# A change to a kernel

A Trainium2 kernel in raw Bass. Each change is traced through the code before it is run; then its result is given, and at the end why.

## The inputs

From the reference program:

~~~python
D_MODEL = 1024
BATCH = 1
SEQ = 512
DEPTH = 2
N_A_LAYERS = DEPTH // 2
N_B_LAYERS = DEPTH - N_A_LAYERS
EPS = 1e-5
N_MOD = 9
D_FF = 2816
FFN_HALF = 0.5
SSM_EXPAND = 2
D_INNER = SSM_EXPAND * D_MODEL
SSM_HEADDIM = 64
SSM_HEADS = D_INNER // SSM_HEADDIM
SSM_GROUPS = 8
SSM_STATE = 128
CONV_WIDTH = 4
CHUNK = 128
CONV_DIM = D_INNER + 2 * SSM_GROUPS * SSM_STATE
IN_PROJ_DIM = D_INNER + CONV_DIM + SSM_HEADS
ATT_HEADS = 16
KV_HEADS = 4
HEAD_DIM = 64
WINDOW = 128
kernel_name = "yoco_mamba2_swa_sink_macaron_adaln"
_drawn_inputs = setup_inputs
def setup_inputs(seed: int = 0) -> dict:
    key = jax.random.key(seed)
    ks = jax.random.split(key, 32)
    f32 = jnp.float32
    nrm = lambda k, shape, s: jax.random.normal(k, shape, f32) * s
    D = D_MODEL
    dt0 = jnp.exp(jax.random.uniform(ks[10], (N_A_LAYERS, SSM_HEADS), f32,
                                     np.log(1e-3), np.log(1e-1)))
    dt_bias = dt0 + jnp.log(-jnp.expm1(-dt0))
    return {
        "x": nrm(ks[0], (BATCH, SEQ, D), 1.0),
        "c": nrm(ks[1], (BATCH, D), 1.0),
        "ffn_norm_w": 1.0 + nrm(ks[2], (DEPTH, 2, D), 0.02),
        "ffn_w_gu": nrm(ks[3], (DEPTH, 2, D, 2 * D_FF), D ** -0.5),
        "ffn_w_down": nrm(ks[4], (DEPTH, 2, D_FF, D), D_FF ** -0.5),
        "mod_w": nrm(ks[5], (DEPTH, D, N_MOD * D), 0.5 * D ** -0.5),
        "mod_b": nrm(ks[6], (DEPTH, N_MOD * D), 0.02),
        "mix_norm_w": 1.0 + nrm(ks[7], (DEPTH, D), 0.02),
        "ssm_w_in": nrm(ks[8], (N_A_LAYERS, D, IN_PROJ_DIM), D ** -0.5),
        "ssm_conv_w": nrm(ks[9], (N_A_LAYERS, CONV_WIDTH, CONV_DIM), CONV_WIDTH ** -0.5),
        "ssm_conv_b": nrm(ks[11], (N_A_LAYERS, CONV_DIM), 0.02),
        "ssm_dt_bias": dt_bias,
        "ssm_a_log": jnp.log(jax.random.uniform(ks[12], (N_A_LAYERS, SSM_HEADS), f32, 1.0, 16.0)),
        "ssm_d": 1.0 + nrm(ks[13], (N_A_LAYERS, SSM_HEADS), 0.1),
        "ssm_norm_w": 1.0 + nrm(ks[14], (N_A_LAYERS, D_INNER), 0.02),
        "ssm_w_out": nrm(ks[15], (N_A_LAYERS, D_INNER, D), D_INNER ** -0.5),
        "kv_norm_w": 1.0 + nrm(ks[16], (D,), 0.02),
        "kv_mod_w": nrm(ks[17], (D, 2 * D), 0.5 * D ** -0.5),
        "kv_mod_b": nrm(ks[18], (2 * D,), 0.02),
        "w_kv": nrm(ks[19], (D, 2 * KV_HEADS * HEAD_DIM), D ** -0.5),
        "b_kv": nrm(ks[20], (2 * KV_HEADS * HEAD_DIM,), 0.02),
        "attn_w_q": nrm(ks[21], (N_B_LAYERS, D, ATT_HEADS * HEAD_DIM), D ** -0.5),
        "attn_b_q": nrm(ks[22], (N_B_LAYERS, ATT_HEADS * HEAD_DIM), 0.02),
        "attn_sinks": nrm(ks[23], (N_B_LAYERS, ATT_HEADS), 0.5),
        "attn_w_o": nrm(ks[24], (N_B_LAYERS, ATT_HEADS * HEAD_DIM, D), (ATT_HEADS * HEAD_DIM) ** -0.5),
        "attn_b_o": nrm(ks[25], (N_B_LAYERS, D), 0.02),
        "final_norm_w": 1.0 + nrm(ks[26], (D,), 0.02),
    }
def setup_inputs(seed=0):
    import zlib
    import numpy as np
    out = dict(_drawn_inputs(seed))
    spreads = {}
    factors = {'ffn_norm_w': 8.0,
     'mix_norm_w': 6.58,
     'ssm_conv_b': 21.217,
     'ssm_d': 200.0,
     'ssm_norm_w': 26.613,
     'kv_norm_w': 21.356,
     'kv_mod_b': 8.0,
     'b_kv': 64.0,
     'attn_b_q': 8.0,
     'attn_sinks': 200.0,
     'attn_b_o': 64.0,
     'final_norm_w': 23.397}
    for name, (base, spread) in spreads.items():
        noise = np.random.default_rng([zlib.crc32(name.encode()), seed]).standard_normal(out[name].shape)
        drawn = base * np.exp(spread * noise) if base else spread * noise
        out[name] = __import__('jax').numpy.asarray(drawn.astype(out[name].dtype))
    for name, factor in factors.items():
        out[name] = (out[name] * factor).astype(out[name].dtype)
    return out
~~~

## The kernel

This version passes the check below. Parts that the changes do not touch are left out, as marked.

~~~python
from contextlib import ExitStack
import concourse.bass as bass
from concourse import mybir
F32 = mybir.dt.float32
F32R = mybir.dt.float32r
ALU = mybir.AluOpType
ACT = mybir.ActivationFunctionType
AX = mybir.AxisListType
P = 128
D = 1024
T = 512
DT = D // P
FF = 2816
FT = FF // P
DIN = 2048
HEADS, GROUPS, HPG, HDIM = 32, 8, 4, 64
NCH = T // P
KV, QH = 4, 16
EPS = 1e-5
MASKED = -3.0e38
RING = 4
ONE = 1
SLAB = 8 * P
GU_SLABS = 2 * FT
DOWN_SPJ = 3
FFN_SLABS = GU_SLABS + DOWN_SPJ * DT
IN_SLABS = 6 * GROUPS
OUT_SLABS = 2 * DT
KV_SLABS = 4
Q_SLABS = DT
O_SLABS = DT
S_FFN0 = 0
S_IN = S_FFN0 + FFN_SLABS
S_OUT = S_IN + IN_SLABS
S_FFN1 = S_OUT + OUT_SLABS
S_KV = S_FFN1 + FFN_SLABS
S_FFN2 = S_KV + KV_SLABS
S_Q = S_FFN2 + FFN_SLABS
S_O = S_Q + Q_SLABS
S_FFN3 = S_O + O_SLABS
SLABS = S_FFN3 + FFN_SLABS
(M_SH1A, M_SC1A, M_G1A, M_SHMA, M_SCMA, M_GMA, M_SH2A, M_SC2A, M_G2A, M_KVSH, M_KVSC,
 M_SH1B, M_SC1B, M_G1B, M_SHMB, M_SCMB, M_GMB, M_SH2B, M_SC2B, M_G2B) = range(20)
NMOD = 20
MOD_FIRST = 2
MOD_GU = GU_SLABS // 8
MOD_DOWN = 4
MOD_FFN = MOD_GU + MOD_DOWN
COLS = {}
# ... lines 50 to 55 left out
NCOLS = _at
SSM_CONV = GROUPS * 4 * 5
NSSM = SSM_CONV + 16 + 16
NROWS_S = 2 * HEADS
NROWS_A = KV * HDIM + QH
def trunk(nc, w_stream, w_mod, w_dt, x_in, cols_in, ssm_cols_in, ssm_rows_in, att_rows_in, out):
    ctx = ExitStack()
    with ctx:
        def sem(name):
            return ctx.enter_context(nc.semaphore(name))
        def sb(stack, name, shape, dt=F32):
            return stack.enter_context(nc.sbuf_tensor(name, shape, dt))
# ... lines 68 to 71 left out
        w_hi_sb = sb(ctx, "w_hi_sb", [P, RING, SLAB], F32R)
        w_lo_sb = sb(ctx, "w_lo_sb", [P, RING, SLAB], F32R)
        tmp = sb(ctx, "tmp", [P, 2, T])
# ... lines 75 to 84 left out
        def col(name):
            return cols[:, COLS[name][0]:COLS[name][1]]
        with ExitStack() as s:
            mod_raw = sb(s, "mod_raw", [P, 2, D])
            mod_acc = sb(s, "mod_acc", [P, D])
            a_hi = sb(s, "a_hi", [P, FT, T], F32R)
            a_lo = sb(s, "a_lo", [P, FT, T], F32R)
        with ExitStack() as s:
            sb(s, "gap0", [P, 3 * D])
# ... lines 94 to 117 left out
                after = sb(r, "after", [P, P])
            ta_hi = sb(s, "ta_hi", [P, HPG, P], F32R)
            ta_lo = sb(s, "ta_lo", [P, HPG, P], F32R)
            el = sb(s, "el", [P, HPG, P])
            ee = sumsq[:, :].rearrange("p (h l) -> p h l", h=HPG)
            gm_t = sb(s, "gm_t", [P, P])
            b_tok = sb(s, "b_tok", [P, P])
            x_pad = sb(s, "x_pad", [P, 2, 2, P])
            x_dec = sb(s, "x_dec", [P, HPG, HDIM])
            state = sb(s, "state", [P, 2, 2, P])
            chunk_dec = sb(s, "chunk_dec", [P, HPG])
        with ExitStack() as s:
            k_all = sb(s, "k_all", [P, 2, T])
            v_all = sb(s, "v_all", [P, NCH, KV * HDIM])
            att_rows = sb(s, "att_rows", [P, NROWS_A])
            with ExitStack() as r:
                sb(r, "gap", [P, 2 * D])
                hkv_hi = sb(r, "hkv_hi", [P, DT, T], F32R)
                hkv_lo = sb(r, "hkv_lo", [P, DT, T], F32R)
            q_all = sb(s, "q_all", [P, DT, T])
            q_cur = sb(s, "q_cur", [P, 2, T])
            k_pad = sb(s, "k_pad", [P, 2, P + T])
            v_pad = sb(s, "v_pad", [P, NCH, 2, P])
            o_hi = sb(s, "o_hi", [P, DT, T], F32R)
            o_lo = sb(s, "o_lo", [P, DT, T], F32R)
            probs = sb(s, "probs", [P, 3, 4, 2 * P])
            probs_t = sb(s, "probs_t", [P, 2, 4, P])
            mask = sb(s, "mask", [P, 2, 2, 2 * P])
            ident_a = sb(s, "ident_a", [P, P])
            bq8 = sb(s, "bq8", [P, DT])
            gb_o = sb(s, "gb_o", [P, DT])
            stat4 = sb(s, "stat4", [P, 3, 6, 4])
        bank = [ctx.enter_context(nc.psum_tensor(f"bank{i}", [P, T], F32)) for i in range(8)]
        raw_loaded = [sem(f"raw_loaded{i}") for i in range(RING)]
        w_hi, w_lo, slab_used = sem("w_hi"), sem("w_lo"), sem("slab_used")
        in_loaded, x_loaded, ssm_loaded, att_loaded = sem("in_loaded"), sem("x_loaded"), sem("ssm_loaded"), sem("att_loaded")
        consts, c_ready = sem("consts"), sem("c_ready")
        mod_loaded = [sem("mod_loaded0"), sem("mod_loaded1")]
        first_loaded = [sem(f"first_loaded{i}") for i in range(8 * MOD_FIRST)]
        first_sq_ready = sem("first_sq_ready")
        mod_step, mod_mm, mod_col = sem("mod_step"), sem("mod_mm"), sem("mod_col")
        col_step = sem("col_step")
        ss_step, sq_ready, x_ready, stat_done, rs_step = (
            sem("ss_step"), sem("sq_ready"), sem("x_ready"), sem("stat_done"), sem("rs_step"))
        t_ready, h_hi_ready, h_lo_ready = sem("t_ready"), sem("h_hi_ready"), sem("h_lo_ready")
        silu_done, a_ready, a_hi_ready, a_lo_ready = (
            sem("silu_done"), sem("a_ready"), sem("a_hi_ready"), sem("a_lo_ready"))
        out_ready, out_stored = sem("out_ready"), sem("out_stored")
        block = ctx.enter_context(nc.Block())
        def load_slab(sp, n, slot):
            sp.wait_ge(w_lo, n - RING + 1)
            sp.dma_start(raw[:, slot, :], w_stream[n]).then_inc(raw_loaded[slot], 16)
        def prep_hi(act, b4, l, width=SLAB):
            s = l % RING
            act.wait_ge(raw_loaded[s], 16 * (b4 + l // RING) + 16)
            act.wait_ge(slab_used, 4 * b4 + l + 1)
            nc.scalar.activation(w_hi_sb[:, s, 0:width], raw[:, s, 0:width], ACT.Copy).then_inc(w_hi, 1)
        def prep_lo(dve, b4, l, width=SLAB):
            s = l % RING
            dve.wait_ge(w_hi, 4 * b4 + l + 1)
            nc.vector.tensor_tensor(w_lo_sb[:, s, 0:width], raw[:, s, 0:width], w_hi_sb[:, s, 0:width],
                                    ALU.subtract).then_inc(w_lo, 1)
        def product3(ps, s_hi, s_lo, m_hi, m_lo, start, stop):
            nc.tensor.matmul(ps, s_hi, m_hi, start=start, stop=False)
            nc.tensor.matmul(ps, s_hi, m_lo, start=False, stop=False)
            return nc.tensor.matmul(ps, s_lo, m_hi, start=False, stop=stop)
        def use_slab(pe, b4, l, ps, m_hi, m_lo, k0=0, tiles=8, ktiles=8, ready=None):
            s = l % RING
            pe.wait_ge(w_lo, 4 * b4 + l + 1)
            for k in range(tiles):
                if ready is not None:
                    ready(k0 + k)
                w = slice(k * P, (k + 1) * P)
                mm = product3(ps, w_hi_sb[:, s, w], w_lo_sb[:, s, w], m_hi[:, k0 + k, :], m_lo[:, k0 + k, :],
                              k0 + k == 0, k0 + k == ktiles - 1)
            mm.then_inc(slab_used, 1)
        def use_pair(pe, b4, l, banks, m_hi, m_lo, ready=None):
            for k in range(8):
                if ready is not None:
                    ready(k)
                w = slice(k * P, (k + 1) * P)
                for q in range(2):
                    s = (l + q) % RING
                    if k == 0:
                        pe.wait_ge(w_lo, 4 * b4 + l + q + 1)
                    mm = product3(banks[q][:, :], w_hi_sb[:, s, w], w_lo_sb[:, s, w], m_hi[:, k, :], m_lo[:, k, :],
                                  k == 0, k == 7)
                    if k == 7:
                        mm.then_inc(slab_used, 1)
        def mod_block(dve, v, k, first=False):
            if first:
                dve.wait_ge(first_loaded[8 * v + k], 16)
                w = first_mod[:, 8 * v + k, :]
            else:
                dve.wait_ge(mod_loaded[k % 2], 16 * (4 * (v - MOD_FIRST) + k // 2) + 16)
                w = mod_raw[:, k % 2, :]
            if k == 0:
                if not first or v > 0:
                    dve.wait_ge(mod_mm, v)
                nc.vector.tensor_scalar(mod_acc[:, :], w, c_act[:, 0:1], None, ALU.mult).then_inc(mod_step, 1)
            else:
                dve.wait_ge(mod_step, 8 * v + k)
                nc.vector.scalar_tensor_tensor(mod_acc[:, :], w, c_act[:, k:k + 1], mod_acc[:, :],
                                               ALU.mult, ALU.add).then_inc(mod_step, 1)
        def mod_sum(pe, v, first=False):
            pe.wait_ge(mod_step, 8 * v + 8)
            if not first:
                pe.wait_ge(mod_col, v)
            for j in range(DT):
                mm = nc.tensor.matmul(bank[7][:, j:j + 1], mod_acc[:, j * P:(j + 1) * P], ones[:, 0:1],
                                      start=True, stop=True)
            mm.then_inc(mod_mm, 1)
        def mod_collect(dve, v):
            dve.wait_ge(mod_mm, v + 1)
            b = cols[:, COLS["modb"][0]:COLS["modb"][1]].rearrange("p (v j) -> p v j", j=DT)
            nc.vector.tensor_tensor(mod[:, v, :], bank[7][:, 0:DT], b[:, v, :], ALU.add).then_inc(mod_col, 1)
        def load_mod(sp, m, slot, first=False):
            if not first:
                sp.wait_ge(mod_step, m - 1)
            sp.dma_start(mod_raw[:, slot, :], w_mod[m]).then_inc(mod_loaded[slot], 16)
        def square(act, st, j):
            nc.scalar.activation(tmp[:, 0, :], x[:, j, :], ACT.Square).then_inc(sq_ready, 1)
        def clear_sum(dve):
            nc.vector.memset(sumsq[:, :], 0.0)
            nc.vector.memset(tmp[:, 0, :], 0.0).then_inc(ss_step, 1)
        def add_square(dve, st, j):
            dve.wait_ge(sq_ready, ONE + 8 * (st - 1) + j)
            dve.wait_ge(ss_step, 9 * (st - 1) + j + 1)
            nc.vector.tensor_tensor(sumsq[:, :], sumsq[:, :], tmp[:, 0, :], ALU.add).then_inc(ss_step, 1)
        def stat_tensor(pe, st):
            pe.wait_ge(ss_step, 9 * st)
            nc.tensor.matmul(bank[6][:, :], ones[:, :], sumsq[:, :], start=True, stop=False)
            pe.wait_ge(sq_ready, ONE + 8 * st)
            nc.tensor.matmul(bank[6][:, :], ones[:, :], tmp[:, 0, :], start=False, stop=True).then_inc(stat_done, 1)
        def rstd_scalar(act, st):
            nc.scalar.activation(spare[:, 10 + st:11 + st], eps[:, 0:1], ACT.Ln)
            act.wait_ge(stat_done, st + 1)
            nc.scalar.activation(rstd[:, :], bank[6][:, :], ACT.Ln, bias=eps[:, 0:1], scale=1.0 / D).then_inc(rs_step, 1)
            act.wait_ge(rs_step, 2 * st + 1)
            nc.scalar.activation(rstd[:, :], rstd[:, :], ACT.Exp, scale=-0.5).then_inc(rs_step, 1)
        def columns_vector(dve, count, sc, w):
            nc.vector.scalar_tensor_tensor(scale_col[:, :], mod[:, sc, :], 1.0, w, ALU.add, ALU.mult).then_inc(col_step, 1)
            dve.wait_ge(col_step, count)
        def norm_vector(dve, st, hs, sh, hi, lo):
            def rest(j):
                dve.wait_ge(h_hi_ready, 8 * hs + j + 1)
                nc.vector.scalar_tensor_tensor(lo[:, j, :], tmp[:, j % 2, :], mod[:, sh, j:j + 1], hi[:, j, :],
                                               ALU.add, ALU.subtract).then_inc(h_lo_ready, 1)
            dve.wait_ge(rs_step, 2 * st + 2)
            for j in range(DT):
                if 8 * hs + j > 1:
                    dve.wait_ge(h_lo_ready, 8 * hs + j - 1)
                nc.vector.scalar_tensor_tensor(tmp[:, j % 2, :], x[:, j, :], scale_col[:, j:j + 1], rstd[:, :],
                                               ALU.mult, ALU.mult).then_inc(t_ready, 1)
                if j:
                    rest(j - 1)
            rest(DT - 1)
        def norm_scalar(act, hs, sh, hi):
            for j in range(DT):
                act.wait_ge(t_ready, 8 * hs + j + 1)
                nc.scalar.activation(hi[:, j, :], tmp[:, j % 2, :], ACT.Identity, bias=mod[:, sh, j:j + 1],
                                     ).then_inc(h_hi_ready, 1)
        def project_turns(eng, body, last, turn):
            turns = DT // body
            if not last:
                with eng.Fori(0, turns) as i:
                    turn(i, False)
            else:
                with eng.Fori(0, turns - 1) as i:
                    turn(i, False)
                turn(turns - 1, True)
        def widths(l, spj):
            return 6 * P if spj == DOWN_SPJ and l % spj == spj - 1 else SLAB
        def project_tensor(pe, n0, ktiles, spj, body, m_hi, m_lo, ready, st, last=False, mod0=None):
            def turn(i, _):
                b4 = n0 // 4 + i * (body * spj // RING)
                for jj in range(body):
                    if spj == 1:
                        pe.wait_ge(x_ready, 8 * (st - 1) + body * i + jj - 1)
                    for s in range(spj):
                        if mod0 is not None and jj % 2 == 1 and s == spj - 1:
                            mod_sum(pe, mod0 + 2 * i + jj // 2)
                        use_slab(pe, b4, jj * spj + s, bank[4 + jj % 2][:, :], m_hi, m_lo, 8 * s,
                                 min(8, ktiles - 8 * s), ktiles, ready if jj == 0 else None)
            project_turns(pe, body, last, turn)
            stat_tensor(pe, st)
        def project_scalar(act, n0, spj, body, st, last=False):
            def turn(i, end):
                b4 = n0 // 4 + i * (body * spj // RING)
                for jj in range(body):
                    for s in range(spj):
                        l = jj * spj + s + 2
                        if not end or l < body * spj:
                            prep_hi(act, b4, l, widths(l, spj))
                    j = body * i + jj
                    act.wait_ge(x_ready, 8 * (st - 1) + j + 1)
                    square(act, st, j)
            project_turns(act, body, last, turn)
        def project_vector(dve, n0, spj, body, gate, st, last=False, mod0=None):
            clear_sum(dve)
            def turn(i, end):
                b4 = n0 // 4 + i * (body * spj // RING)
                for jj in range(body):
                    v = None if mod0 is None else mod0 + 2 * i + jj // 2
                    at = 5 * (jj % 2)
                    for s in range(spj):
                        if v is not None:
                            mod_block(dve, v, at + s)
                        l = jj * spj + s + 2
                        if not end or l < body * spj:
                            prep_lo(dve, b4, l, widths(l, spj))
                    if v is not None:
                        for k in range(at + spj, 8 if jj % 2 else 5):
                            mod_block(dve, v, k)
                        if jj % 2 == 1:
                            mod_collect(dve, v)
                    j = body * i + jj
                    add_square(dve, st, j)
                    dve.wait_ge(slab_used, RING + 4 * b4 + (jj + 1) * spj)
                    nc.vector.scalar_tensor_tensor(x[:, j, :], bank[4 + jj % 2][:, :], gate(j), x[:, j, :],
                                                   ALU.mult, ALU.add).then_inc(x_ready, 1)
            project_turns(dve, body, last, turn)
            if mod0 is not None:
                dve.wait_ge(mod_col, mod0 + MOD_DOWN)
        def ffn_turns(eng, mod0, turn):
            turns = FT // 2
            if mod0 is None:
                with eng.Fori(0, turns) as i:
                    turn(i, None, 0)
            else:
                with eng.Fori(0, MOD_GU) as v:
                    for part in range(2):
                        turn(2 * v + part, mod0 + v, part)
                turn(turns - 1, None, 0)
        def down_mod(mod0):
            return None if mod0 is None else mod0 + MOD_GU
        def ffn_tensor(pe, k, n0, hs, st, mod0=None, last=False):
            def turn(i, v, part):
                b4 = n0 // 4 + i
                for u in range(2):
                    use_pair(pe, b4, 2 * u, bank[2 * u:2 * u + 2], h_hi, h_lo,
                             (lambda j: pe.wait_ge(h_lo_ready, 8 * hs + j + 1)) if u == 0 else None)
                if part == 1:
                    mod_sum(pe, v)
            ffn_turns(pe, mod0, turn)
            project_tensor(pe, n0 + GU_SLABS, FT, DOWN_SPJ, 4, a_hi, a_lo,
                           lambda f: pe.wait_ge(a_lo_ready, ONE + FT * k + f + 1), st, last, down_mod(mod0))
        def ffn_scalar(act, k, n0, st, mod0=None, last=False):
            def turn(i, v, part):
                b4 = n0 // 4 + i
                for u in range(2):
                    f = 2 * i + u
                    prep_hi(act, b4, 2 * u + 2)
                    prep_hi(act, b4, 2 * u + 3)
                    act.wait_ge(slab_used, RING + 4 * b4 + 2 * u + 1)
                    act.wait_ge(a_ready, ONE + FT * k + f)
                    nc.scalar.activation(tmp[:, 0, :], bank[2 * u][:, :], ACT.Silu).then_inc(silu_done, 1)
                    act.wait_ge(a_ready, ONE + FT * k + f + 1)
                    nc.scalar.activation(a_hi[:, f, :], tmp[:, 1, :], ACT.Copy).then_inc(a_hi_ready, 1)
            ffn_turns(act, mod0, turn)
            project_scalar(act, n0 + GU_SLABS, DOWN_SPJ, 4, st, last)
        def ffn_vector(dve, k, n0, g, st, mod0, cols_before, last=False):
            def turn(i, v, part):
                b4 = n0 // 4 + i
                for u in range(2):
                    f = 2 * i + u
                    for q in range(2):
                        if v is not None:
                            mod_block(dve, v, 4 * part + 2 * u + q)
                        prep_lo(dve, b4, 2 * u + 2 + q)
                    dve.wait_ge(silu_done, FT * k + f + 1)
                    dve.wait_ge(slab_used, RING + 4 * b4 + 2 * u + 2)
                    dve.wait_ge(a_lo_ready, ONE + FT * k + f)
                    nc.vector.tensor_tensor(tmp[:, 1, :], tmp[:, 0, :], bank[2 * u + 1][:, :],
                                            ALU.mult).then_inc(a_ready, 1)
                    dve.wait_ge(a_hi_ready, FT * k + f + 1)
                    nc.vector.tensor_tensor(a_lo[:, f, :], tmp[:, 1, :], a_hi[:, f, :],
                                            ALU.subtract).then_inc(a_lo_ready, 1)
                if part == 1:
                    mod_collect(dve, v)
            ffn_turns(dve, mod0, turn)
            dve.wait_ge(mod_col, g + 1)
            nc.vector.tensor_scalar(gate_col[:, :], mod[:, g, :], 0.5, None, ALU.mult).then_inc(col_step, 1)
            dve.wait_ge(col_step, cols_before + 1)
            project_vector(dve, n0 + GU_SLABS, DOWN_SPJ, 4, lambda j: gate_col[:, bass.ds(j, 1)], st, last,
                           down_mod(mod0))
        wdt_split, dtp_done, soft_act, soft_dve, dec_done = (
            sem("wdt_split"), sem("dtp_done"), sem("soft_act"), sem("soft_dve"), sem("dec_done"))
        ssm_consts = sem("ssm_consts")
        z_read, conv_init, conv_step = sem("z_read"), sem("conv_init"), sem("conv_step")
        silu_x, silu_z = sem("silu_x"), sem("silu_z")
        ta_ready, turned, seg_ready, sum_ready = sem("ta_ready"), sem("turned"), sem("seg_ready"), sem("sum_ready")
        el_ready, ee_ready = sem("el_ready"), sem("ee_ready")
        cd_ready = sem("cd_ready")
        g_ready, mixed, y_done, st_done, state_ready = (
            sem("g_ready"), sem("mixed"), sem("y_done"), sem("st_done"), sem("state_ready"))
        gate_step, gsq_ready, gstat_done, grs_step = (
            sem("gate_step"), sem("gsq_ready"), sem("gstat_done"), sem("grs_step"))
        yn_ready, y_hi_ready, y_lo_ready = sem("yn_ready"), sem("y_hi_ready"), sem("y_lo_ready")
        cb = bank[4][:, 3 * P:4 * P]
        chunk = [slice(c * P, (c + 1) * P) for c in range(NCH)]
        def scan_a_tensor(pe, g, pp, c):
            if c == 0:
# ... lines 421 to 425 left out
            pe.wait_ge(ta_ready, 4 * g + c + 1)
            for n, (tri, ready) in enumerate(((after_r, seg_ready), (ones_r, sum_ready))):
                for part in (ta_hi, ta_lo):
                    mm = nc.tensor.matmul(bank[5 + n][:, :], tri[:, :], part[:, :, :].rearrange("p h l -> p (h l)"),
                                          start=(part is ta_hi), stop=(part is ta_lo))
                mm.then_inc(ready, 1)
        def scan_b_tensor(pe, g, c):
            pe.wait_ge(mixed, 4 * g + c + 1)
            if c:
                pe.wait_ge(state_ready, 3 * g + c)
            for pair in range(2):
                ps = bank[2 + pair][:, chunk[c]]
                for r in range(2):
                    mm = nc.tensor.matmul(ps, x_pad[:, r, pair, :], el[:, 2 * pair + r, :],
                                          start=(r == 0), stop=(c == 0 and r == 1))
                if c:
                    for r in range(2):
                        mm = nc.tensor.matmul(ps, state[:, r, pair, :], ee[:, 2 * pair + r, :],
                                              start=False, stop=(r == 1))
            mm.then_inc(y_done, 1)
            if c < NCH - 1:
                nc.tensor.matmul(bank[7][:, 0:HPG * HDIM], b_tok[:, :], x_dec[:, :, :].rearrange("p h d -> p (h d)"),
                                 start=True, stop=True).then_inc(st_done, 1)
        def ssm_tensor(pe):
            n4 = S_IN // 4
            ready = lambda j: pe.wait_ge(h_lo_ready, 8 * 1 + j + 1)
            use_pair(pe, n4, 0, bank[0:2], h_hi, h_lo, ready)
            pe.wait_ge(wdt_split, 2)
            for k in range(DT):
                mm = product3(bank[4][0:HEADS, :], wdt_hi[:, k, :], wdt_lo[:, k, :], h_hi[:, k, :], h_lo[:, k, :],
                              k == 0, k == DT - 1)
            mm.then_inc(dtp_done, 1)
            use_slab(pe, n4, 2, bank[2][:, :], h_hi, h_lo)
            pe.wait_ge(soft_act, 1)
            pe.wait_ge(ssm_consts, 6)
            for c in range(NCH):
                mm = nc.tensor.transpose(bank[5][:, c * HEADS:(c + 1) * HEADS], rstd[0:HEADS, chunk[c]],
                                         ident[0:HEADS, 0:HEADS])
            mm.then_inc(dtp_done, 1)
            use_slab(pe, n4, 3, bank[3][:, :], h_hi, h_lo)
            pe.wait_ge(soft_dve, SOFT_A + 1)
            nc.tensor.matmul(bank[5][:, 0:NCH * HEADS], after[:, :], a_tok[:, :, :].rearrange("p c h -> p (c h)"),
                             start=True, stop=True).then_inc(dec_done, 1)
            def group(i, pp, last=False):
                g = 2 * i + pp
                b4 = n4 + 1 + 3 * i
                def slab(s):
                    if s < 2:
                        pe.wait_ge(conv_step, 3 * (4 * g + 3 + s))
                    elif s < 4:
                        pe.wait_ge(z_read, 2 * g + s - 1)
                    else:
                        pe.wait_ge(conv_step, 3 * (4 * g + 1 + s))
                    use_slab(pe, b4, 6 * pp + s, bank[s % 2][:, :], h_hi, h_lo)
# ... lines 480 to 482 left out
                for c in range(NCH):
                    if c and not last:
                        slab(c + 1)
                    if c in (1, 2) and last:
                        pe.wait_ge(z_read, 2 * g + c)
                        pe.wait_ge(y_lo_ready, ONE + 8)
                        use_slab(pe, b4, 6 * pp + c + 1, bank[c - 1][:, :], y_hi, y_lo, 0, 8, 16)
                    scan_b_tensor(pe, g, c)
# ... lines 491 to 494 left out
                for t in range(2):
                    pe.wait_ge(gsq_ready, 2 * g + t + 1)
                    mm = nc.tensor.matmul(bank[7][:, :], ones[:, :], zs[:, t, :], start=(t == 0), stop=(t == 1))
                mm.then_inc(gstat_done, 1)
            with pe.Fori(0, GROUPS // 2 - 1) as i:
                group(i, 0)
# ... lines 501 to 503 left out
            def turn(i, first):
                for part in range(1 if first else 0, 2):
                    for jj in range(2):
                        if part == 0:
                            pe.wait_ge(x_ready, 8 + 2 * i - 1 + jj)
                        use_slab(pe, S_OUT // 4 + i, 2 * part + jj, bank[jj][:, :], y_hi, y_lo, 8 * part, 8, 16,
                                 (lambda f: pe.wait_ge(y_lo_ready, ONE + f + 1)) if first else None)
            turn(0, True)
            with pe.Fori(1, DT // 2) as i:
                turn(i, False)
            stat_tensor(pe, 2)
        SOFT_A = 17
        def conv_cols(g, t, tap):
            v = ssm_cols[:, 0:SSM_CONV].rearrange("p (g t k) -> p g t k", g=GROUPS, t=4)
            return v[:, g, t, tap:tap + 1]
        def conv_tile(pp, t):
            return xs[:, pp, t, :] if t < 2 else bc[:, pp, t - 2, :]
        def conv_scalar(act, g, pp, t, used, ps):
            act.wait_ge(slab_used, used)
            nc.scalar.activation(conv_tile(pp, t), ps, ACT.Identity, bias=conv_cols(g, t, 4),
                                 scale=conv_cols(g, t, 3)).then_inc(conv_init, 1)
        def conv_vector(dve, g, pp, t, ps):
            y = conv_tile(pp, t)
            dve.wait_ge(conv_init, 4 * g + t + 1)
            for back in range(1, 4):
                if back > 1:
                    dve.wait_ge(conv_step, 3 * (4 * g + t) + back - 1)
                nc.vector.scalar_tensor_tensor(y[:, back:], ps[:, 0:T - back], conv_cols(g, t, 3 - back),
                                               y[:, back:], ALU.mult, ALU.add).then_inc(conv_step, 1)
        def silu_tiles(act, g, pp, tiles):
            for t in tiles:
                act.wait_ge(conv_step, 3 * (4 * g + t + 1))
                nc.scalar.activation(conv_tile(pp, t), conv_tile(pp, t), ACT.Silu).then_inc(silu_x, 1)
        def ssm_scalar(act):
            n4 = S_IN // 4
# ... lines 539 to 560 left out
            def group(i, pp, last=False):
# ... lines 562 to 564 left out
                def z_copy(t):
                    act.wait_ge(slab_used, used + t + 1)
                    if t == 0:
                        act.wait_ge(gstat_done, ONE + g)
                    nc.scalar.activation(zs[:, t, :], bank[t][:, :], ACT.Copy).then_inc(z_read, 1)
                def scan(c):
                    act.wait_ge(seg_ready, 4 * g + c + 1)
                    nc.scalar.activation(el[:, :, :].rearrange("p h l -> p (h l)"), bank[5][:, :],
                                         ACT.Exp).then_inc(el_ready, 1)
                    act.wait_ge(sum_ready, 4 * g + c + 1)
                    nc.scalar.activation(sumsq[:, :], bank[6][:, :],
                                         ACT.Exp).then_inc(ee_ready, 1)
# ... lines 577 to 588 left out
                for t in range(2):
                    act.wait_ge(z_read, 2 * g + t + 1)
                    nc.scalar.activation(zs[:, t, :], zs[:, t, :], ACT.Silu).then_inc(silu_z, 1)
                if not last:
                    silu_tiles(act, g + 1, 1 - pp, range(2))
                for t in range(2):
                    act.wait_ge(gate_step, 4 * g + 2 * t + 2)
                    nc.scalar.activation(zs[:, t, :], tmp[:, t, :], ACT.Square).then_inc(gsq_ready, 1)
                if not last:
                    conv_scalar(act, g + 1, 1 - pp, 3, used + 6, bank[1][:, :])
                    silu_tiles(act, g + 1, 1 - pp, range(2, 4))
                act.wait_ge(gstat_done, ONE + g + 1)
                nc.scalar.activation(rstd[:, :], bank[7][:, :], ACT.Ln, bias=eps[:, 0:1],
                                     scale=1.0 / (2 * P)).then_inc(grs_step, 1)
                act.wait_ge(grs_step, 2 * g + 1)
                nc.scalar.activation(rstd[:, :], rstd[:, :], ACT.Exp, scale=-0.5).then_inc(grs_step, 1)
                for t in range(2):
                    act.wait_ge(yn_ready, 2 * g + t + 1)
                    nc.scalar.activation(y_hi[:, 2 * g + t, :], tmp[:, t, :], ACT.Copy).then_inc(y_hi_ready, 1)
            with act.Fori(0, GROUPS // 2 - 1) as i:
                group(i, 0)
# ... lines 610 to 612 left out
            def turn(i, first):
                b4 = S_OUT // 4 + i
                if not first:
                    prep_hi(act, b4, 2)
                    prep_hi(act, b4, 3)
                for jj in range(2):
                    prep_hi(act, b4, 4 + jj)
                    act.wait_ge(x_ready, 8 + 2 * i + jj + 1)
                    square(act, 2, 2 * i + jj)
# ... lines 622 to 624 left out
        def ssm_vector(dve):
# ... lines 626 to 628 left out
            def link(ins):
                step[0] += 1
                ins.then_inc(soft_dve, 1)
                dve.wait_ge(soft_dve, step[0])
# ... lines 633 to 671 left out
            def by_head(tok, c, g):
                return tok[:, c, :].rearrange("p (g h) -> p g h", h=HPG)[:, g, :]
            def decays(g, c):
                u = upto[:, :].unsqueeze(1).broadcast_to([P, HPG, P])
                for ta, tok in ((ta_hi, a_hi_tok), (ta_lo, a_lo_tok)):
                    a = by_head(tok, c, g).unsqueeze(2).broadcast_to([P, HPG, P])
                    op = nc.vector.tensor_tensor(ta[:, :, :], u, a, ALU.mult)
                op.then_inc(ta_ready, 1)
            def group(i, pp, last=False):
# ... lines 681 to 733 left out
                dve.wait_ge(silu_z, 2 * g + 2)
                dve.wait_ge(y_lo_ready, ONE + 2 * g)
                for t in range(2):
                    nc.vector.scalar_tensor_tensor(tmp[:, t, :], xs[:, pp, t, :],
                                                   ssm_cols[:, bass.ds(2 * g + (SSM_CONV + t), 1)],
                                                   bank[2 + t][:, :], ALU.mult, ALU.add).then_inc(gate_step, 1)
                    dve.wait_ge(gate_step, 4 * g + 2 * t + 1)
                    nc.vector.tensor_tensor(tmp[:, t, :], tmp[:, t, :], zs[:, t, :], ALU.mult).then_inc(gate_step, 1)
                if not last:
                    conv_vector(dve, g + 1, 1 - pp, 3, bank[1])
# ... lines 744 to 759 left out
            group(GROUPS // 2 - 1, 1, last=True)
            dve.wait_ge(y_lo_ready, ONE + 16)
            clear_sum(dve)
            def turn(i, first):
                b4 = S_OUT // 4 + i
                if not first:
                    prep_lo(dve, b4, 2)
                    prep_lo(dve, b4, 3)
                for jj in range(2):
                    j = 2 * i + jj
                    prep_lo(dve, b4, 4 + jj)
                    add_square(dve, 2, j)
                    dve.wait_ge(slab_used, RING + 4 * b4 + 3 + jj)
                    nc.vector.scalar_tensor_tensor(x[:, j, :], bank[jj][:, :], mod[:, M_GMA, bass.ds(j, 1)], x[:, j, :],
                                                   ALU.mult, ALU.add).then_inc(x_ready, 1)
# ... lines 775 to 778 left out
        def kv_tensor(pe):
            n4 = S_KV // 4
            ready = lambda j: pe.wait_ge(h_lo_ready, 8 * 3 + j + 1)
            use_pair(pe, n4, 0, bank[0:2], hkv_hi, hkv_lo, ready)
            for l in range(2, 4):
                pe.wait_ge(w_lo, 4 * n4 + l + 1)
                for c in range(NCH):
                    for k in range(DT):
                        w = slice(k * P, (k + 1) * P)
                        mm = product3(bank[l][:, chunk[c]], hkv_hi[:, k, chunk[c]], hkv_lo[:, k, chunk[c]],
                                      w_hi_sb[:, l, w], w_lo_sb[:, l, w], k == 0, k == DT - 1)
                mm.then_inc(slab_used, 1)
        def kv_scalar(act):
            n4 = S_KV // 4
            prep_hi(act, n4, 2)
            prep_hi(act, n4, 3)
            norm_scalar(act, 4, M_SH1B, h_hi)
            for l in range(2):
                act.wait_ge(slab_used, RING + S_KV + l + 1)
                b = COLS["b_k"][0] + l
                nc.scalar.activation(k_all[:, l, :], bank[l][:, :], ACT.Identity, bias=cols[:, b:b + 1]).then_inc(k_ready, 1)
            prep_hi(act, n4, 4)
            prep_hi(act, n4, 5)
        def kv_vector(dve):
# ... lines 803 to 810 left out
            for l in range(2, 4):
                dve.wait_ge(slab_used, RING + S_KV + l + 1)
                o = slice((l - 2) * P, (l - 1) * P)
                nc.vector.tensor_tensor(v_all[:, :, o], bank[l][:, :].rearrange("p (c d) -> p c d", c=NCH),
# ... lines 815 to 821 left out
        def att_tensor(pe):
            ready = lambda j: pe.wait_ge(h_lo_ready, 8 * 5 + j + 1)
            with pe.Fori(0, 2) as i:
                pe.wait_ge(q_ready, ONE + 4 * i)
                use_pair(pe, S_Q // 4 + i, 0, bank[0:2], h_hi, h_lo, ready)
                use_pair(pe, S_Q // 4 + i, 2, bank[2:4], h_hi, h_lo)
            pe.wait_ge(att_consts, 6)
            def scores(kt, n):
# ... lines 830 to 833 left out
                if half == 0:
                    pe.wait_ge(q_cur_ready, 4 * kt + tt + 1)
                pe.wait_ge(masked, ONE + 2 * (u - 1 if n > 1 else 8 * kt))
                for ab in range(2):
                    for b in range(2):
                        q0 = (2 * half + b) * P
                        mm = nc.tensor.matmul(bank[2 * half + ab][:, b * 2 * P:(b + 1) * 2 * P],
                                              q_cur[:, tt % 2, q0:q0 + P], k_pad[:, ab, q0:q0 + 2 * P],
                                              start=True, stop=True)
                    mm.then_inc(scored, 1)
            def turn(kt, n):
                half = n % 2
                pe.wait_ge(normed, 8 * kt + n + 1)
                for ab in range(2):
                    for b in range(2):
                        for part in range(2):
                            if half == 0 and b == 0 and part == 0:
                                continue
                            mm = nc.tensor.transpose(bank[4 + ab][:, (2 * b + part) * P:(2 * b + part + 1) * P],
                                                     probs[:, n % 3, 2 * ab + b, part * P:(part + 1) * P], ident_a[:, :])
                    mm.then_inc(probs_turned, 1)
            def values(kt, n):
                tt, half = n // 2, n % 2
# ... lines 857 to 860 left out
                if half == 0:
                    pe.wait_ge(o_lo_ready, ONE + 4 * kt + max(tt - 1, 0))
                for b in range(2):
                    blk = 2 * half + b
                    parts = [(ab, part) for part in range(2) for ab in range(2) if blk + part > 0]
                    for m, (ab, part) in enumerate(parts):
                        mm = nc.tensor.matmul(bank[6 + tt % 2][:, blk * P:(blk + 1) * P], v_pad[:, blk - 1 + part, ab, :],
                                              probs_t[:, ab, 2 * b + part, :], start=(m == 0), stop=(m == len(parts) - 1))
                mm.then_inc(o_done, 1)
            with pe.Fori(0, 2) as kt:
                for n in range(3):
                    scores(kt, n)
                for n in range(8):
# ... lines 874 to 876 left out
                    values(kt, n)
            project_tensor(pe, S_O, 8, 1, 4, o_hi, o_lo, lambda f: pe.wait_ge(o_lo_ready, ONE + f + 1), 5)
        def att_scalar(act):
            act.wait_ge(bq_ready, 1)
            with act.Fori(0, 2) as i:
                for u in range(2):
                    prep_hi(act, S_Q // 4 + i, 2 * u + 2)
                    prep_hi(act, S_Q // 4 + i, 2 * u + 3)
                    for t in range(2 * u, 2 * u + 2):
                        act.wait_ge(slab_used, RING + S_Q + 4 * i + t + 1)
                        nc.scalar.activation(q_all[:, 4 * i + t, :], bank[t][:, :], ACT.Identity,
                                             bias=bq8[:, bass.ds(4 * i + t, 1)], scale=HDIM ** -0.5).then_inc(q_ready, 1)
            act.wait_ge(q_ready, ONE + 8)
            def copy_q(kt, tt):
                if tt >= 2:
                    act.wait_ge(scored, ONE + 2 * (8 * kt + 2 * tt - 2))
                else:
                    act.wait_ge(scored, ONE + 16 * kt)
                nc.scalar.activation(q_cur[:, tt % 2, :], q_all[:, 4 * kt + tt, :], ACT.Copy).then_inc(q_cur_ready, 1)
            def exponentials(kt, n):
                u = 8 * kt + n
                st = stat4[:, n % 3, :, :]
                act.wait_ge(max_step, 4 * u + 4)
                for m in range(4):
                    nc.scalar.activation(probs[:, n % 3, m, :], probs[:, n % 3, m, :], ACT.Exp, bias=st[:, 1, m:m + 1],
                                         accum_out=st[:, 3, m:m + 1]).then_inc(exp_ready, 1)
                nc.scalar.activation(st[:, 2, :], st[:, 2, :], ACT.Exp).then_inc(sink_exp, 1)
            def turned(kt, n):
                lo = P if n % 2 == 0 else 0
                for ab in range(2):
                    act.wait_ge(probs_turned, 2 * (8 * kt + n) + ab + 1)
                    nc.scalar.activation(probs_t[:, ab, :, :].rearrange("p n q -> p (n q)")[:, lo:],
                                         bank[4 + ab][:, lo:], ACT.Copy).then_inc(pt_ready, 1)
            def output_hi(kt, tt):
                act.wait_ge(o_done, ONE + 8 * kt + 2 * tt + 2)
                nc.scalar.activation(o_hi[:, 4 * kt + tt, :], bank[6 + tt % 2][:, :], ACT.Copy).then_inc(o_hi_ready, 1)
            with act.Fori(0, 2) as kt:
# ... lines 914 to 927 left out
        def att_vector(dve):
# ... lines 929 to 941 left out
            def pads(kt):
                for ab in range(2):
                    half = slice(ab * HDIM, (ab + 1) * HDIM)
                    nc.vector.tensor_copy(k_pad[half, ab, P:], k_all[half, kt, :]).then_inc(pad_ready, 1)
                dve.wait_ge(o_done, ONE + 8 * kt)
                v = v_all[:, :, :].rearrange("p c (k d) -> p c k d", k=2)
                for ab in range(2):
                    half = slice(ab * HDIM, (ab + 1) * HDIM)
                    op = nc.vector.tensor_copy(v_pad[:, :, ab, half], v[:, :, kt, half])
                op.then_inc(pad_ready, 1)
            def mask_and_max(kt, n):
# ... lines 953 to 957 left out
                for ab in range(2):
                    dve.wait_ge(scored, ONE + 2 * u + ab + 1)
                    nc.vector.tensor_tensor(probs[:, n % 3, 2 * ab:2 * ab + 2, :],
                                            bank[2 * half + ab][:, :].rearrange("p (b k) -> p b k", b=2),
                                            mask[:, half, :, :], ALU.add).then_inc(masked, 1)
                dve.wait_ge(masked, ONE + 2 * u + 2)
                nc.vector.tensor_reduce(st[:, 0, :], probs[:, n % 3, :, :], AX.X, ALU.max).then_inc(max_step, 1)
                dve.wait_ge(max_step, 4 * u + 1)
# ... lines 966 to 985 left out
            def output_lo(kt, tt):
                dve.wait_ge(o_hi_ready, 4 * kt + tt + 1)
                nc.vector.tensor_tensor(o_lo[:, 4 * kt + tt, :], bank[6 + tt % 2][:, :], o_hi[:, 4 * kt + tt, :],
                                        ALU.subtract).then_inc(o_lo_ready, 1)
# ... lines 990 to 1007 left out
        def _(sp):
# ... lines 1009 to 1020 left out
                def gu_turn(i, blocks):
                    for u in range(2):
                        for q in range(2):
                            if blocks:
                                load_mod(sp, 4 * i + (m0 + 2 * u + q), q)
                            load_slab(sp, 4 * i + (n0 + 2 * u + q), (n0 + 2 * u + q) % RING)
# ... lines 1027 to 1029 left out
                def down_turn(i, last):
                    for jj in range(4):
                        for q in range(3 if jj % 2 else 5):
                            k = 8 * (jj // 2) + 5 * (jj % 2) + q
                            if not last or k < 14:
                                load_mod(sp, 16 * i + (m0 + 8 * MOD_GU + k), k % 2)
                            if q < DOWN_SPJ:
                                l = n0 + GU_SLABS + DOWN_SPJ * jj + q
                                load_slab(sp, 4 * DOWN_SPJ * i + l, l % RING)
                for i in range(2):
                    down_turn(i, i == 1)
            def slabs(n0, n1):
                whole = (n1 - n0) // RING
                with sp.Fori(0, whole) as i:
                    for q in range(RING):
                        load_slab(sp, 4 * i + (n0 + q), (n0 + q) % RING)
                for n in range(n0 + whole * RING, n1):
                    load_slab(sp, n, n % RING)
            slabs_and_mods(6, 8 * mods0 + 2)
            sp.wait_ge(slab_used, RING + S_IN)
            sp.dma_start(ssm_cols[:, :], ssm_cols_in).then_inc(ssm_loaded, 16)
            sp.dma_start(wdt[:, :, :].rearrange("p k h -> p (k h)"), w_dt).then_inc(ssm_loaded, 16)
            sp.dma_start(ssm_rows[:, :], ssm_rows_in.partition_broadcast(P)).then_inc(ssm_loaded, 16)
            slabs(S_IN + 6, S_FFN1 + 6)
            sp.wait_ge(slab_used, RING + S_FFN1)
            for m in range(2):
                load_mod(sp, 8 * mods1 + m, m)
# ... lines 1057 to 1065 left out
        def _(pool):
            nc.gpsimd.memset(ones[:, :], 1.0).then_inc(slab_used, RING)
            nc.gpsimd.memset(eps[:, :], EPS).then_inc(consts, 1)
            for n, starts_at_one in enumerate((sq_ready, a_ready, a_lo_ready, y_lo_ready, gstat_done, q_ready, scored, masked,
                                               o_done, o_lo_ready)):
                nc.gpsimd.memset(spare[:, n:n + 1], 0.0).then_inc(starts_at_one, 1)
            pool.wait_ge(slab_used, RING + S_IN)
            pool.wait_ge(a_lo_ready, ONE + FT)
            for m, fill in ((after, 0.0), (upto, 1.0), (ident, 0.0)):
                nc.gpsimd.memset(m[:, :], fill).then_inc(ssm_consts, 1)
# ... lines 1076 to 1080 left out
            nc.gpsimd.affine_select(out=ident[:, :], in_=ident[:, :], compare_op=ALU.not_equal, fill=1.0, base=0,
                                    pattern=[[-1, P]], channel_multiplier=1).then_inc(ssm_consts, 1)
            pool.wait_ge(slab_used, RING + S_Q)
            nc.gpsimd.memset(mask[:, :, :, :], 0.0).then_inc(att_consts, 1)
            nc.gpsimd.memset(ident_a[:, :], 0.0).then_inc(att_consts, 1)
# ... lines 1086 to 1099 left out
        def _(act):
            act.wait_ge(in_loaded, 16)
            nc.scalar.activation(c_act[:, :], col("c"), ACT.Silu).then_inc(c_ready, 1)
            act.wait_ge(x_loaded, 16)
            for j in range(DT):
# ... lines 1105 to 1165 left out
        def _(pe):
            pe.wait_ge(slab_used, RING)
            for j in range(DT):
                pe.wait_ge(first_sq_ready, j + 1)
                mm = nc.tensor.matmul(bank[6][:, :], ones[:, :], first_sq[:, j, :], start=(j == 0), stop=(j == DT - 1))
            mm.then_inc(stat_done, 1)
            mod_sum(pe, 0, first=True)
            mod_sum(pe, 1)
# ... lines 1174 to 1182 left out
    def tiles(w):
        kt, nt = w.shape[0] // P, w.shape[1] // P
        return np.ascontiguousarray(w.reshape(kt, P, nt, P).transpose(2, 1, 0, 3)).reshape(nt, P, kt * P)
    def cut(w, per):
        n, _, width = w.shape
        full = np.zeros((n, P, per * SLAB), w.dtype)
        full[:, :, :width] = w
        return full.reshape(n, P, per, SLAB).transpose(0, 2, 1, 3).reshape(n * per, P, SLAB)
    def ffn(layer, half):
        gu = i["ffn_w_gu"][layer, half]
        pairs = np.stack([tiles(gu[:, :FF]), tiles(gu[:, FF:])], 1).reshape(GU_SLABS, P, SLAB)
        return [pairs, cut(tiles(i["ffn_w_down"][layer, half]), DOWN_SPJ)]
    def columns(v):
        return v.reshape(-1, P).T
    w_in = i["ssm_w_in"][0]
    z, xbc = tiles(w_in[:, :DIN]), tiles(w_in[:, DIN:DIN + DIN + 2 * GROUPS * P])
    def group_order(t, g):
        return [t[2 * g], t[2 * g + 1], t[16 + g], t[24 + g]]
# ... lines 1201 to 1228 left out
def kernel(**inputs):
    import numpy as np
    import concourse.bacc as bacc
    from concourse.bass_utils import run_bass_kernel_spmd
    arrays = lay_out({k: np.asarray(v) for k, v in inputs.items()})
    nc = bacc.Bacc("TRN2", target_bir_lowering=False, num_devices=1)
    args = [nc.dram_tensor(n, a.shape, mybir.dt.from_np(a.dtype), kind="ExternalInput").ap() for n, a in arrays.items()]
    out = nc.dram_tensor("trunk_out", (P, DT, T), F32, kind="ExternalOutput").ap()
    trunk(nc, *args, out)
    r = run_bass_kernel_spmd(nc, [arrays], core_ids=[0])
    got = r.results[0]["trunk_out"]
    return got.transpose(2, 1, 0).reshape(1, T, D)
~~~

## The check

Each version is built for the chip and then run in the instruction-level simulator with its race detector on. The run must end, and the outputs must be finite and agree with the reference within bounds. A version can fail by a data race, a semaphore race, a deadlock, NaN or inf, wrong values, a read of memory that it has not written, or a refusal by the build. The simulator fills memory that was never written with NaN and refuses most reads of bytes that still belong to an earlier tile.

## Change 1, to the kernel above

~~~diff
--- before.py
+++ after.py
@@ -160,8 +160,8 @@
         ss_step, sq_ready, x_ready, stat_done, rs_step = (
             sem("ss_step"), sem("sq_ready"), sem("x_ready"), sem("stat_done"), sem("rs_step"))
         t_ready, h_hi_ready, h_lo_ready = sem("t_ready"), sem("h_hi_ready"), sem("h_lo_ready")
-        silu_done, a_ready, a_hi_ready, a_lo_ready = (
-            sem("silu_done"), sem("a_ready"), sem("a_hi_ready"), sem("a_lo_ready"))
+        gate_half, silu_done, a_ready, a_hi_ready, a_lo_ready = (
+            sem("gate_half"), sem("silu_done"), sem("a_ready"), sem("a_hi_ready"), sem("a_lo_ready"))
         out_ready, out_stored = sem("out_ready"), sem("out_stored")
         block = ctx.enter_context(nc.Block())
         def load_slab(sp, n, slot):
@@ -191,19 +191,23 @@
                 mm = product3(ps, w_hi_sb[:, s, w], w_lo_sb[:, s, w], m_hi[:, k0 + k, :], m_lo[:, k0 + k, :],
                               k0 + k == 0, k0 + k == ktiles - 1)
             mm.then_inc(slab_used, 1)
-        def use_pair(pe, b4, l, banks, m_hi, m_lo, ready=None):
-            for k in range(8):
-                if ready is not None:
-                    ready(k)
-                w = slice(k * P, (k + 1) * P)
-                for q in range(2):
-                    s = (l + q) % RING
-                    if k == 0:
-                        pe.wait_ge(w_lo, 4 * b4 + l + q + 1)
-                    mm = product3(banks[q][:, :], w_hi_sb[:, s, w], w_lo_sb[:, s, w], m_hi[:, k, :], m_lo[:, k, :],
-                                  k == 0, k == 7)
-                    if k == 7:
-                        mm.then_inc(slab_used, 1)
+        def use_pair(pe, b4, l, banks, m_hi, m_lo, ready=None, parts=1):
+            for part in range(parts):
+                t = slice(part * (T // parts), (part + 1) * (T // parts))
+                for k in range(8):
+                    if ready is not None and part == 0:
+                        ready(k)
+                    w = slice(k * P, (k + 1) * P)
+                    for q in range(2):
+                        s = (l + q) % RING
+                        if k == 0 and part == 0:
+                            pe.wait_ge(w_lo, 4 * b4 + l + q + 1)
+                        mm = product3(banks[q][:, t], w_hi_sb[:, s, w], w_lo_sb[:, s, w], m_hi[:, k, t], m_lo[:, k, t],
+                                      k == 0, k == 7)
+                        if k == 7 and part == parts - 1:
+                            mm.then_inc(slab_used, 1)
+                        elif k == 7 and q == 0:
+                            mm.then_inc(gate_half, 1)
         def mod_block(dve, v, k, first=False):
             if first:
                 dve.wait_ge(first_loaded[8 * v + k], 16)
@@ -356,7 +360,7 @@
                 b4 = n0 // 4 + i
                 for u in range(2):
                     use_pair(pe, b4, 2 * u, bank[2 * u:2 * u + 2], h_hi, h_lo,
-                             (lambda j: pe.wait_ge(h_lo_ready, 8 * hs + j + 1)) if u == 0 else None)
+                             (lambda j: pe.wait_ge(h_lo_ready, 8 * hs + j + 1)) if u == 0 else None, 2)
                 if part == 1:
                     mod_sum(pe, v)
             ffn_turns(pe, mod0, turn)
@@ -369,9 +373,11 @@
                     f = 2 * i + u
                     prep_hi(act, b4, 2 * u + 2)
                     prep_hi(act, b4, 2 * u + 3)
+                    act.wait_ge(gate_half, FT * k + f + 1)
+                    act.wait_ge(a_ready, ONE + FT * k + f)
+                    nc.scalar.activation(tmp[:, 0, 0:T // 2], bank[2 * u][:, 0:T // 2], ACT.Silu)
                     act.wait_ge(slab_used, RING + 4 * b4 + 2 * u + 1)
-                    act.wait_ge(a_ready, ONE + FT * k + f)
-                    nc.scalar.activation(tmp[:, 0, :], bank[2 * u][:, :], ACT.Silu).then_inc(silu_done, 1)
+                    nc.scalar.activation(tmp[:, 0, T // 2:T], bank[2 * u][:, T // 2:T], ACT.Silu).then_inc(silu_done, 1)
                     act.wait_ge(a_ready, ONE + FT * k + f + 1)
                     nc.scalar.activation(a_hi[:, f, :], tmp[:, 1, :], ACT.Copy).then_inc(a_hi_ready, 1)
             ffn_turns(act, mod0, turn)
~~~

### Trace

1. The diff, hunk by hunk.
- Hunk 1 adds the semaphore `gate_half`.
- Hunk 2 gives `use_pair` an argument `parts`. It splits the T columns into slices `t`, writes `banks[q][:, t]`, reads `m_hi[:, k, t]` and `m_lo[:, k, t]`, keeps `ready` and the `w_lo` waits on part 0, moves `slab_used` to the last part, and increments `gate_half` at `k == 7`, `q == 0` of earlier parts.
- Hunk 3 makes `ffn_tensor` pass `parts=2`; this touches banks 0 to 3.
- Hunk 4 splits the Silu in `ffn_scalar` into two halves. The first reads `bank[2 * u][:, 0:T // 2]` after `gate_half` and `a_ready`; the second reads `bank[2 * u][:, T // 2:T]` after `slab_used` and carries `silu_done`.

2. Other callers of `use_pair`. `ssm_tensor`, `kv_tensor` and the printed calls in `att_tensor` pass no `parts`. Then `t` is 0:512, and `part == parts - 1` holds, so each `k == 7` product increments `slab_used` and the `elif` is never reached. These calls emit what they emitted before.

3. Shapes and legality. Each `bank[i]` is `[P, T]` in F32: 512 values, 2 KiB a partition, exactly one PSUM bank. With `parts=2`, `t` is 0:256 (bytes 0 to 1023) and then 256:512 (bytes 1024 to 2047) of the same bank. A matmul has a stationary `[128, 128]` slice, a moving `[128, 256]` slice and a `[128, 256]` output inside one bank. ScalarE may read PSUM, and both starts are multiples of 4 bytes. One more semaphore is small against the 256 on the core, of which some are reserved. The operands are legal.

4. Accumulation flags. Does `start` of part 1 damage part 0? In each bank, part 0 runs `k` = 0 to 7 with `start` at `k == 0` and `stop` at `k == 7`, and only then part 1 begins. The Trainium skill, "PSUM — Partial Sum Buffer", states that a first matmul clears the written-bits of the whole bank on its quadrants but leaves the data. Part 0 is complete by then and receives no further matmul, so columns 0:256 keep their sums. Part 1 overwrites 256:512 at its first matmul and adds for the other 23. The values come out the same as with one group.

5. The count of `gate_half`. Each FFN call of `use_pair` increments it once, on the third matmul of `product3` at part 0, `k == 7`, `q == 0`. There are two calls a turn and `FT // 2` = 11 turns, so 22 increments per FFN, equal to `FT`. The semaphore is not in the `starts_at_one` list, so it starts at 0. The wait is `act.wait_ge(gate_half, FT * k + f + 1)`. For FFN 0: f = 0 needs 1, f = 11 needs 12, f = 21 needs 22. For FFN 1, f = 0 needs 23; for FFN 3, f = 21 needs 88, the total. All increments sit on matmuls, and the Trainium skill, "TensorE: Matmul & The Clock Gate", states that matmuls start and end in program order. Each wait is therefore met by one increment. The calls of `ffn_scalar` are left out, so `k` is taken as in `silu_done, FT * k + f + 1`.

6. The count of `slab_used`. Two increments per call remain, at part 1, `k == 7`, for q = 0 and q = 1. FFN 0, i = 0, u = 0: it rises from `RING` = 4 to 5 and then 6. The second Silu waits for `RING + 4 * b4 + 2 * u + 1` = 5, and the multiply on VectorE waits for 6. `prep_hi` overwrites a slot of `w_hi_sb` only after `slab_used`, which now follows the reads of both parts. The weight ring stays ordered.

7. Deadlock? ScalarE, i = 0, u = 0: `prep_hi` for l = 2 and 3 needs `slab_used` of 3 and 4, met at once; then `gate_half` 1, which TensorE gives after `w_lo` 1 and 2 and `h_lo_ready`. For u = 1: `prep_hi` for l = 4 and 5 needs 5 and 6, given by pair 0; `gate_half` 2 comes from pair 1, which needs `w_lo` 3 and 4, and VectorE issues those before its `silu_done` wait. TensorE gains no new wait. No cycle forms.

8. The buffer `tmp[:, 0, :]`. The wait `a_ready, ONE + FT * k + f` moved up and stands before the first Silu, so both halves are written after the multiply of f − 1 has read `tmp[:, 0, :]`. The halves are disjoint. The first Silu carries no increment, and `silu_done` sits on the second. The scalar queue is strict FIFO for engine instructions; whether that orders the completion of the first write before the increment of the second, the Trainium skill does not say. The question stays open and is met later than the access in step 9.

9. The first Silu against TensorE. FFN 0, i = 0, u = 0. TensorE order: part 0 ends with q = 0 (`gate_half` becomes 1), then three matmuls into `bank[1][:, 0:256]`, then part 1 starts with `product3(banks[0][:, 256:512], ...)` at `k == 0`. The `ready` call and the `w_lo` wait are both guarded by `part == 0`, so part 1 contains no wait. It writes `bank[0][:, 256:512]` 24 times, alternating with `bank[1]`.
ScalarE, once `gate_half` is 1 and `a_ready` is 1 (the starting value), runs `nc.scalar.activation(tmp[:, 0, 0:T // 2], bank[2 * u][:, 0:T // 2], ACT.Silu)`, a read of `bank[0]` on all 128 partitions.
Does anything order that read against the part 1 writes? The read does not wait for them: `slab_used` 5 is waited for only after it. The writes do not wait for the read: it increments nothing, and TensorE has no wait there. The columns differ, but bank and quadrants are the same. The Trainium skill, "PSUM — Partial Sum Buffer", states that two engines on one bank and quadrant collide even on disjoint columns, a TensorE write against a ScalarE read included, and that guards must go by bank, not by address. This is an unordered PSUM bank conflict.

10. The other trips. u = 1 repeats it on `bank[2]` with `gate_half` 2. For i = 5, u = 0, f = 10: `gate_half` 11 releases the read of `bank[0]` while part 1 writes it. For i = 10, u = 1, f = 21 the same holds on `bank[2]`. All 88 pairs lack the order.

11. The second Silu and the multiply. After `slab_used` 5, all writes to `bank[0]` are complete and only three matmuls into `bank[1]` remain, so the second Silu has its bank alone. The multiply reads `bank[1]` after 6. The next writes to `bank[0]`, at i = 1, wait for `w_lo` 5, from `prep_lo` for l = 4, which needs `w_hi` 5; that `prep_hi` follows both Silus of f = 0 and the `a_ready` 2 wait, which implies the multiply has finished. Reuse of the banks is covered.

12. Weighing. Build, counts, accumulation and progress hold. The unordered pair of step 9 is missing its order on every schedule and is met in the first pair of FFN 0. The open question of step 8 ranks below it and would be of the same kind. The forecast is a data race: ScalarE reading `bank[0][:, 0:256]` while TensorE writes `bank[0][:, 256:512]`.

Verdict before the run: it fails with a data race (chance of passing: 7 in 100).

### Result

The version failed with a data race.

~~~text
PsumBankConflict: PSUM bank conflict (core 0): Activation READ(bank0) and the earlier PE WRITE(bank0) both use PSUM bank 0, partitions 0-31, and nothing orders them: the earlier instruction is PE instruction #87 and engine Activation is only synchronized with PE instructions through #69.
Prior Instruction I-6643 :  PE Matmult out=[dt.float32@bank0_set+256:[[512, 128], [1, 256]]] in=[dt.float32r@h_hi_set+1280:[[4096, 128], [1, 256]], dt.float32r@w_lo_sb_set+256:[[4096, 128], [1, 128]]] start_tensor_calc=False stop_tensor_calc=False tile_size=(128, 128) tile_position=(0, 0) 
Current Instruction I-716 : ACT Activation wait:S[a_ready]>=R[Activation_tmp_712] out=[dt.float32@tmp_set:[[1024, 128], [1, 256]]] in=[dt.float32@bank0_set:[[512, 128], [1, 256]], 0, 1, 0] func=ActivationFunctionType.Silu 
~~~

## Trying a fix

Step 9 found it. The Activation reads `bank0_set` columns 0:256; PE #87 writes `bank0_set+256`, while Activation knows PE only through #69. Part 1 of the gate needs its own bank, idle during gate/up: `bank[4 + u]`. Delaying the read would lose the overlap.

~~~diff
--- before.py
+++ after.py
@@ -192,5 +192,5 @@
                               k0 + k == 0, k0 + k == ktiles - 1)
             mm.then_inc(slab_used, 1)
-        def use_pair(pe, b4, l, banks, m_hi, m_lo, ready=None, parts=1):
+        def use_pair(pe, b4, l, banks, m_hi, m_lo, ready=None, parts=1, late=None):
             for part in range(parts):
                 t = slice(part * (T // parts), (part + 1) * (T // parts))
@@ -203,5 +203,6 @@
                         if k == 0 and part == 0:
                             pe.wait_ge(w_lo, 4 * b4 + l + q + 1)
-                        mm = product3(banks[q][:, t], w_hi_sb[:, s, w], w_lo_sb[:, s, w], m_hi[:, k, t], m_lo[:, k, t],
+                        ps = late if part and q == 0 else banks[q]
+                        mm = product3(ps[:, t], w_hi_sb[:, s, w], w_lo_sb[:, s, w], m_hi[:, k, t], m_lo[:, k, t],
                                       k == 0, k == 7)
                         if k == 7 and part == parts - 1:
@@ -361,5 +362,5 @@
                 for u in range(2):
                     use_pair(pe, b4, 2 * u, bank[2 * u:2 * u + 2], h_hi, h_lo,
-                             (lambda j: pe.wait_ge(h_lo_ready, 8 * hs + j + 1)) if u == 0 else None, 2)
+                             (lambda j: pe.wait_ge(h_lo_ready, 8 * hs + j + 1)) if u == 0 else None, 2, bank[4 + u])
                 if part == 1:
                     mod_sum(pe, v)
@@ -378,5 +379,5 @@
                     nc.scalar.activation(tmp[:, 0, 0:T // 2], bank[2 * u][:, 0:T // 2], ACT.Silu)
                     act.wait_ge(slab_used, RING + 4 * b4 + 2 * u + 1)
-                    nc.scalar.activation(tmp[:, 0, T // 2:T], bank[2 * u][:, T // 2:T], ACT.Silu).then_inc(silu_done, 1)
+                    nc.scalar.activation(tmp[:, 0, T // 2:T], bank[4 + u][:, T // 2:T], ACT.Silu).then_inc(silu_done, 1)
                     act.wait_ge(a_ready, ONE + FT * k + f + 1)
                     nc.scalar.activation(a_hi[:, f, :], tmp[:, 1, :], ACT.Copy).then_inc(a_hi_ready, 1)
~~~

The first Silu has `bank[2 * u]` alone; the second reads `bank[4 + u]` after `slab_used`. The new risk is reuse of banks 4 and 5. The first down slab waits for `w_lo` of l = 44, whose `prep_hi` follows both Silus of f = 20; `bank[5]` comes later still, after f = 21. Earlier readers should be covered by `h_lo_ready`. Counts are unchanged. What remains is the left-out lines and step 8, the first Silu without an increment. Chance of passing: 88 in 100.

The patched version passed the check.

The pass confirms that the reported conflict is gone and that banks 4 and 5 are free in the gate/up turns, their left-out users included; the patched version was not run on a chip. The patch cures the fault: it adds no wait and keeps the early read of the first half beside the part 1 matmuls. Its price is two more PSUM banks held in those turns. No other printed place needs mending.

## Why change 1 failed

PSUM must be guarded by bank and quadrant, not by address: this is the rule that step 9 takes from the Trainium skill's PSUM page. Before the change, the one Silu waited for `slab_used`, which came after the last write to `bank[2 * u]`.

A chip would be harmed where the two accesses overlap in time: `PSUM_COLLISION`, status 1004 and wrong data read (not run).

The trace in hindsight. Step 9 decided it, and its reading holds.

The patched version still writes both parts of the up product into the one bank `bank[2 * u + 1]`, so its correct values bear out step 4 there. The gate's parts now lie in two banks, `bank[2 * u]` and `bank[4 + u]`.

Step 8's first Silu without an increment is still in the patched version. The simulator accepted it with `silu_done` on the second Silu alone; on a chip the question was not run.

The argument of step 11 carries over to the new banks. TensorE reuses `bank[4]` or `bank[5]` only behind a `w_lo` wait, and the `prep_hi` for that slab comes after the second Silu that read the bank.

Step 5 took `k` from left-out calls and said so; steps 2, 7 and 11 also leaned on left-out callers and opening `prep_hi`/`prep_lo` calls.

To carry over. When a change lets ScalarE or VectorE read part of a PSUM tile early, check that the semaphore it waits on follows the earlier TensorE writes to that whole bank and quadrant, not only to the columns read, and that any later TensorE write there waits for the read. A `[128, 512]` F32 tile is one bank, so splitting its columns gives no safe overlap; putting the parts in different banks does, once every other user of the added bank is ordered.
